# A change to a kernel

A Trainium2 kernel in raw Bass. Each change is traced through the code before it is run; then its result is given, and at the end why.

## The inputs

From the reference program:

~~~python
D_MODEL = 2048
BATCH = 1
SEQ = 256
DEPTH = 2
N_A_LAYERS = DEPTH // 2
N_B_LAYERS = DEPTH - N_A_LAYERS
RMS_EPS = 1e-6
L2_EPS = 1e-6
NEG_INF = -1e30
FORCE_SCORE = 1e4
GDN_QK_HEADS = 16
GDN_V_HEADS = 32
GDN_HEAD_DIM = 128
GDN_QK_DIM = GDN_QK_HEADS * GDN_HEAD_DIM
GDN_V_DIM = GDN_V_HEADS * GDN_HEAD_DIM
GDN_CONV_DIM = 2 * GDN_QK_DIM + GDN_V_DIM
GDN_CONV = 4
GDN_CHUNK = 64
GDN_IN_DIM = GDN_CONV_DIM + GDN_V_DIM + 2 * GDN_V_HEADS
NSA_HEADS = 16
NSA_KV_GROUPS = 4
NSA_HEADS_PER_GROUP = NSA_HEADS // NSA_KV_GROUPS
NSA_HEAD_DIM = 128
NSA_Q_DIM = NSA_HEADS * NSA_HEAD_DIM
NSA_IN_DIM = NSA_Q_DIM + 3 * NSA_HEADS
NSA_KV_DIM = 6 * NSA_KV_GROUPS * NSA_HEAD_DIM
CMP_BLOCK = 32
CMP_STRIDE = 16
CMP_HIDDEN = 256
SEL_BLOCK = 64
SEL_COUNT = 16
WINDOW = 512
Q_BLOCK = 128
SEL_RATIO = SEL_BLOCK // CMP_STRIDE
SEL_OVERLAP_W = (1.0, 2.0, 2.0, 2.0, 1.0)
FFN_HIDDEN = -(-8 * D_MODEL // (3 * 256)) * 256
kernel_name = "yoco_gdn_nsa_hybrid"
~~~

The reference program's inputs, by name, type and shape:

~~~text
x: float32 [1, 256, 2048]
mixer_norm_g: float32 [2, 2048]
ffn_norm_g: float32 [2, 2048]
ffn_w_gate_up: float32 [2, 2048, 11264]
ffn_w_down: float32 [2, 5632, 2048]
gdn_w_in: float32 [1, 2048, 12352]
gdn_conv_w: float32 [1, 4, 8192]
gdn_a_log: float32 [1, 32]
gdn_dt_bias: float32 [1, 32]
gdn_out_norm_g: float32 [1, 128]
gdn_w_out: float32 [1, 4096, 2048]
kv_norm_g: float32 [2048]
kv_w: float32 [2048, 3072]
cmp_pos: float32 [32, 128]
cmp_w1_k: float32 [4096, 256]
cmp_w2_k: float32 [256, 128]
cmp_w1_v: float32 [4096, 256]
cmp_w2_v: float32 [256, 128]
nsa_w_in: float32 [1, 2048, 2096]
nsa_w_out: float32 [1, 2048, 2048]
final_norm_g: float32 [2048]
~~~

## The kernel

This version passes the check below. Parts that the changes do not touch are left out, as marked.

~~~python
import concourse.bass as bass
from concourse import mybir
from contextlib import ExitStack
P = 128
SEQ, DM = 256, 2048
NT = SEQ // P
KT = DM // P
COLS = 512
CHK = 4
CHUNK = CHK * COLS
PIECE = CHUNK // 2
WS = 4
HEADS = 32
GROUPS = 8
FFN_H = 5632
FBLK = FFN_H // COLS
KVG = 4
CB = 15
CMPB = 32
EPS = 1e-6
RAWS = 4
LEVELS, QUADS = 6, 4
STEP_UPS = LEVELS + 1
C_GDN = 16 * GROUPS
C_FFN = 12 * FBLK
C_KV, C_CMP, C_ATT = 24, 8, 32
B_FFN0 = C_GDN
B_KV = B_FFN0 + C_FFN
B_CMP = B_KV + C_KV
B_ATT = B_CMP + C_CMP
B_FFN1 = B_ATT + C_ATT
CHUNKS = B_FFN1 + C_FFN
FFN_PIECE = {"11": 0, "21": 1, "13": 0, "24": 0, "pa": 2, "pb": 3}
FFN_ORDER = 4 * ["11 21 13 24 pa pb"]
FFN_OPS = [(kind, j, 4 * j + FFN_PIECE[kind]) for j in range(4) for kind in FFN_ORDER[j].split()] +     [("d", n, 16 + n) for n in range(8)]
# ... lines 36 to 41 stand in the diff
def surplus(o):
    return MORE * ((o >= O_KV - 8) + (o >= O_END - 8))
K_ID, K_TRI, K_ONE = [P * i for i in range(3)]
K_EPS = 3 * P
K_NH = K_EPS + 1
K_EARLY = 3 * P + 16
K_CAP, K_STRT, K_M1, K_M1T, K_LV = [K_EARLY + P * i for i in range(5)]
K_I32 = K_LV + QUADS * 32
K_C1 = K_I32 + 32
K_D1 = K_C1 + 32
K_D0 = K_D1 + P
K_CD = K_D1 + 2 * P
K_CV = K_CD + NT * CB
K_SL = K_CV + NT * CB
K_END = K_SL + 16
A_CONV, A_GAIN = 0, GROUPS * 32
A_ALOG = A_GAIN + 5 * KT
A_DT = A_ALOG + HEADS
A_ONG = A_DT + HEADS
A_POS = A_ONG + 1
A_END = A_POS + CMPB
GW = 36
AW = 28
PREP, SOLVE, OUT, ONCE = "prep", "solve", "out", "once"
# ... lines 66 to 74 left out
    if it not in GDN_PIECES:
# ... lines 76 to 86 left out
    for it in sorted(GDN_PIECES):
# ... lines 88 to 96 left out
def gdn_acc(it, part, n):
    return ACCS.get((it, part, n), 0) if isinstance(it, int) and it in GDN_PIECES else GDN_ACC.get(part, 0)
# ... lines 99 to 102 left out
def gdn_table(which, text):
    return sorted([(int(hs), name, GDN_PAIR.get(name), which) for hs, *names in (line.split() for line in
# ... lines 105 to 246 left out
def gdn_steps(it, hs):
    table = {0: FIRST_STEPS, 1: SOLVE_1 + PREP_1, LATE_Z: SOLVE_7 + PREP_7, GROUPS: LAST_STEPS,
             GROUPS + 1: []}.get(it) if isinstance(it, int) else None
# ... lines 250 to 252 left out
def att_run(part, g, lo=0, hi=8):
    return [(part, g, n) for n in range(lo, hi)]
# ... lines 255 to 263 left out
def att_table(text):
    return [(int(at), name, ATT_PAIR.get(name)) for at, *names in (line.split() for line in text.strip().split("\n"))
# ... lines 266 to 281 left out
def att_steps(it, at):
    table = {0: ATT_ONCE, KVG + 1: []}.get(it, ATT_CHAIN)
    return [(name, p, it if name == "q_t" or it == 0 else it - 1) for s, name, p in table
            if s == at and not (name == "q_t" and it == KVG)]
class Phase:
    def __init__(self, start, lists, lo=0, hi=0, body=()):
        self.start, self.lo, self.hi = dict(start), lo, hi
        self.per = {k: sum(q == k for q, _ in body) for k in start}
        self.base, self.index = {}, {}
        n = dict(start)
        its = sorted([i for i in lists if i < lo]) + (["body"] if hi > lo else []) + sorted(i for i in lists if i >= hi)
        for i in its:
            self.base[i] = dict(n)
# ... lines 295 to 299 left out
            times = hi - lo if i == "body" else 1
            n = {k: n[k] + times * seen[k] for k in n}
        self.end = n
    def before(self, name, it):
        key = it if isinstance(it, int) and it in self.base else "body"
        pair, at = self.index[key][name]
        value = self.base[key][pair] + at
        return value if key != "body" else (it - self.lo) * self.per[pair] + value
    def after(self, name, it):
        return self.before(name, it) + 1
def gdn_uses(it):
    uses, slots = [], gdn_slots(it)
    key = it if it in (0, 1, LATE_Z, GROUPS, GROUPS + 1) else None
    for hs in range(32):
        part, n = slots.get(hs, (None, 0))
# ... lines 315 to 318 left out
        uses += [(f"x{p}", m) for m, p, _ in gdn_steps(key, hs) if p is not None]
# ... lines 320 to 327 left out
    for at in range(16):
# ... lines 329 to 347 left out
FFN0 = Phase(NORM1.end, {0: ffn_uses(True, False), FBLK - 1: ffn_uses(True, True), FBLK: ffn_uses(False, True)}, 1, FBLK - 1,
# ... lines 349 to 355 left out
FFN1 = Phase(NORM4.end, {0: ffn_uses(True, False), FBLK - 1: ffn_uses(True, True), FBLK: ffn_uses(False, True)}, 1, FBLK - 1,
             ffn_uses(True, True))
class Chain:
    def __init__(self, eng, semaphore):
        self.eng, self.sem, self.n, self.seen = eng, semaphore, 0, 0
    def link(self, instruction):
        instruction.then_inc(self.sem, 1)
        self.n, self.seen = self.n + 1, self.seen + 1
        self.eng.wait_ge(self.sem, self.n)
    def loop(self, lo, hi, per, body):
        base = self.n
        with self.eng.Fori(lo, hi) as it:
            self.n, self.seen = (it - lo) * per + base, 0
            body(it)
            assert self.seen == per, (self.seen, per)
        self.n = base + (hi - lo) * per
def build(nc, stream, consts, params, tails, w2, gfin, x, xt, out):
    f32, f32r = mybir.dt.float32, mybir.dt.float32r
    ALU, ACT, AX = mybir.AluOpType, mybir.ActivationFunctionType, mybir.AxisListType
    MUL, ADD, SUB = ALU.mult, ALU.add, ALU.subtract
# ... lines 376 to 379 left out
    rows_dram = nc.dram_tensor("gdn_rows", (GROUPS, 1024), f32, kind="Internal").ap()
    def sb(name, shape, dt=f32):
        return ctx.enter_context(nc.sbuf_tensor(name, shape, dt))
    def sem(name):
        return ctx.enter_context(nc.semaphore(name))
    def psum(name):
        return ctx.enter_context(nc.psum_tensor(name, [P, NT * COLS], f32))
    with ctx:
        RAW = sb("RAW", [P, RAWS, PIECE])
        W_HI, W_LO = (sb(n, [P, WS, PIECE], f32r) for n in ("W_HI", "W_LO"))
        X_HI, X_LO = (sb(n, [P, KT * SEQ], f32r) for n in ("X_HI", "X_LO"))
# ... lines 391 to 400 left out
        def w(off, n):
            return WORK[:, off:off + n]
# ... lines 403 to 412 left out
            c = r if c is None else c
            return units(ap)[32 * r:32 * r + 32, :, 32 * c:32 * c + 32]
        def band(ap, r, n=32):
            return units(ap)[32 * r:32 * r + n, :, :]
        def odd(ap):
            return ap.rearrange("p u (a two n) -> p u a two n", two=2, n=32)[:, :, :, 1, :]
        def every(at, n=8):
            return K[:, at:at + P].unsqueeze(1).broadcast_to([P, n, P])
        ident, tri, ones = K[:, K_ID:K_ID + P], K[:, K_TRI:K_TRI + P], K[:, K_ONE:K_ONE + P]
        ong_col = PRM[:, A_ONG:A_ONG + 1]
        eps_col, minus_half = K[:, K_EPS:K_EPS + 1], K[:, K_NH:K_NH + 8]
        sumsq_c, rstd_c, rstd_q = SM[:, 0:2], SM[:, 2:4], SM[:, 4:6]
        osum_c, ors_c = SM[:, 8:16], SM[:, 16:24]
        tokraw = w(0, 1024)
        cin = WORK[:, 1024:1024 + 4 * 259].rearrange("p (b n) -> p b n", n=259)
        VN, QK1 = sb("VN", [P, 1024]), sb("QK1", [P, 512])
        vin = [VN[:, u * P:(u + 1) * P] for u in range(8)]
        cq, cv, qkn, vb, E, ES, N, AT, UF, zs = [w(2064 + 1024 * i, 1024) for i in range(10)]
        S, kd = w(2064 + 10240, 512), w(2064 + 10752, 512)
        tailraw = w(7 * 1024, 1024)
        XT = w(2064, KT * SEQ)
        junk = w(8 * 1024, DM)
        sg, hid = w(0, 1024), w(1024, 1024)
# ... lines 436 to 441 stand in the diff
        b0 = 4672
        tkv, kvT = [w(b0, 1024), w(b0 + 1024, 1024)], [w(b0 + 2048, 1024), w(b0 + 3072, 1024)]
        KV_TO = {0: kvT[0], 1: kvT[1], 2: kT[0], 4: kT[1]}
        XP, hc, hcT = w(b0 + 4096, 2048), w(b0 + 6144, 512), w(b0 + 6656, 256)
        w2s, tailraw2 = w(b0 + 7168, 512), w(b0 + 7680, KT * 64)
        qtok, qT, sm1_a, p1T, oacc, tmpo = [w(b0 + 1024 * i, 1024) for i in range(6)]
        sm0_a, p0T = w(b0 + 6144, 512), w(b0 + 6656, 512)
        sm1, sm0 = (sm1_a, VN[:, :]), (sm0_a, QK1[:, :])
        pcT = WORK[0:CB, b0 + 7168:b0 + 8192]
        scc, scb, small = w(b0 + 8192, 120), w(b0 + 8320, 120), w(b0 + 8448, 64)
        gsig = w(b0 + 8512, 96)
        hn = tiles2(w(8 * 1024, NT * DM))
        gfs = w(2 * 1024, DM)
        fin_junk, fin_parts = w(4 * 1024, NT * DM), SM[:, 8:16]
        (in_head, in_const, in_masks, sm_zero, x_first, tail_in, w2_in, fin_in, pad_zero, hi_ready, lo_ready, w_used, x_hi, sumsq, rstd, tail_hi, tail_lo,
         gate_abs, gate_exp, gate_ea, gate_ln, gate_g, gate_cum, gate_fac, rows_out, rows_in, conv_done, silu_done, sq_done, rb_done,
         qkn_done, qk1_done, cw_ready, gp_ready, dif_done, exp_done, n_ready, n_hi, n_strict, tu_fill, tu_ready, nc_done, nm_done, u_turned, u_ready, osq_done, osum_done,
         ors_done, o_scaled, act_hi, xp_done, xp_hi, xp_lo, mx_done, p_exp, sc_max, sc_exp, pc_ready,
         att_done, fin_mean, y_dve, y_act, out_done, dve_chain, pool_chain,
         t_done, m1_out, mix, silu_f, hid_done, z_step, z_hi, z_lo, act_lo) = (sem(n) for n in (
             "in_head in_const in_masks sm_zero x_first tail_in w2_in fin_in pad_zero hi_ready lo_ready w_used x_hi sumsq rstd tail_hi tail_lo "
             "gate_abs gate_exp gate_ea gate_ln gate_g gate_cum gate_fac rows_out rows_in conv_done silu_done sq_done rb_done "
             "qkn_done qk1_done cw_ready gp_ready dif_done exp_done n_ready n_hi n_strict tu_fill tu_ready nc_done nm_done u_turned u_ready osq_done osum_done "
             "ors_done o_scaled act_hi xp_done xp_hi xp_lo mx_done p_exp sc_max sc_exp pc_ready "
             "att_done fin_mean y_dve y_act out_done dve_chain pool_chain "
# ... lines 467 to 473 stand in the diff
        side_out = [sem(f"side_out{i}") for i in range(2)]
        def wait_past(eng, semaphore, n):
            if not (isinstance(n, int) and n == 0):
                eng.wait_ge(semaphore, n)
        def gdn_c(it):
            counts = {n: len(gdn_slots(n)) for n in range(GROUPS + 2)}
            return sum(counts[n] for n in range(it)) if isinstance(it, int) else it * 32 + (counts[0] + counts[1] - 64)
        def gdn_pieces(it):
            slots = gdn_slots(it if isinstance(it, int) else 2)
            return {hs: (*slots[hs], h) for h, hs in enumerate(sorted(slots))}
        def gdn_act(g):
            return (B_HI, B_LO) if isinstance(g, int) and g == GROUPS - 2 else (A_HI, A_LO)
        def gdn_done(eng, name, it):
            eng.wait_ge(side_out[GDN_PAIR[name]], GDN.after(name, it))
        def ffn_c(ob, it):
# ... lines 489 to 494 stand in the diff
            last = isinstance(it, int) and it == FBLK - 1
            return (("d", e - 32, e - 32) if last else FFN_OPS[e - 32]), 1
        def att_act(g):
            return (TR, UR) if g % 2 else (A_HI, A_LO)
        def att_last(g):
            return O_ATT + 1 + [p for it in ATT_PIECES for p in it].index(("out", g, 7))
        def raw_piece(h):
            return RAW[:, h % RAWS, :]
        def products(pe, c, h, acc, hi, lo, first, last, base=0):
            pe.wait_ge(lo_ready, c + (h + 1))
            for q in range(2):
                for t in range(NT):
                    dst = ACC[acc][:, t * COLS:(t + 1) * COLS]
                    at = (base + 2 * (h % 2) + q) * SEQ + t * P
                    wh, wl = (b[:, h % WS, q * COLS:(q + 1) * COLS] for b in (W_HI, W_LO))
                    nc.tensor.matmul(dst, hi[:, at:at + P], wh, start=first and h % 2 == 0 and q == 0, stop=False)
                    nc.tensor.matmul(dst, hi[:, at:at + P], wl, start=False, stop=False)
                    m = nc.tensor.matmul(dst, lo[:, at:at + P], wh, start=False, stop=last and h % 2 == 1 and q == 1)
            m.then_inc(w_used, 1)
        def turn(pairs, p):
            for to, src in pairs:
                m = nc.tensor.transpose(SIDE[p][:, to:to + P], src, ident)
            m.then_inc(side_full[p], 1)
# ... lines 518 to 567 left out
        def gdn_step_tensor(pe, name, p, g, it):
# ... lines 569 to 572 left out
            kind, lv = name[0], int(name[1:]) if name[1:].isdigit() else None
# ... lines 574 to 615 left out
            elif kind == "y":
# ... lines 617 to 628 left out
            elif kind == "t":
# ... lines 630 to 672 left out
        def gdn_tensor(pe, it):
            c, pieces = gdn_c(it), gdn_pieces(it)
            first, last = (isinstance(it, int) and it == n for n in (0, GROUPS + 1))
            for hs in range(32):
                part, n, h = pieces.get(hs, (None, 0, 0))
# ... lines 678 to 696 left out
        def three(dst, hi, lo, wh, wl, start, stop):
            nc.tensor.matmul(dst, hi, wh, start=start, stop=False)
            nc.tensor.matmul(dst, hi, wl, start=False, stop=False)
            return nc.tensor.matmul(dst, lo, wh, start=False, stop=stop)
        def up_products(pe, c, e):
            kind, j, _ = FFN_OPS[e]
            pe.wait_ge(lo_ready, c + (e + 1))
            m1, m6, m7, m5 = (ACC[i][:, k * COLS:(k + 1) * COLS] for i in range(2) for k in range(2))
            c11, c12, c21, c22 = (SIDE[1 - i][:, k * COLS:(k + 1) * COLS] for i in range(2) for k in range(2))
            kt = 4 * j + (2 if kind[0] == "p" else 0)
# ... lines 707 to 712 left out
            todo = {"11": [(m1, a11, 0, f, l), (c12, z3, 1, f, False)],
# ... lines 714 to 718 left out
                    "pb": [(c12, a11, 0, False, l), (c22, a21, 0, False, l), (c11, a12, 1, False, l),
                           (c21, a22, 1, False, l)]}[kind]
            for dst, (hi, lo), half, start, stop in todo:
                wh, wl = (b[:, e % WS, half * COLS:(half + 1) * COLS] for b in (W_HI, W_LO))
                m = three(dst, hi, lo, wh, wl, start, stop)
            m.then_inc(w_used, 1)
        def ffn_tensor(pe, ph, ob, norm, it, nxt):
            c = ffn_c(ob, it)
            first = isinstance(it, int) and it == 0
            final_ = isinstance(it, int) and it == FBLK
# ... lines 729 to 743 left out
            for k in range(0 if first else 4):
                pe.wait_ge(acc_out[k % 2], ph.before(f"down{k}", it))
                if k == 0:
                    pe.wait_ge(act_lo, it + (FBLK if ph is FFN1 else 0))
                if k == 3 and not final_:
                    pe.wait_ge(hid_done, it + (FBLK - 1 if ph is FFN1 else 0))
# ... lines 750 to 773 left out
        def compress_tensor(pe):
            for kv in range(2):
                pe.wait_ge(xp_lo, kv + 1)
                pe.wait_ge(acc_out[kv], CMP.before(f"hid{kv}", 0))
                for k in range(8):
                    h = 8 * kv + k
                    pe.wait_ge(lo_ready, O_CMP + h + 1)
# ... lines 781 to 787 left out
                    m.then_inc(w_used, 1)
# ... lines 789 to 873 left out
            for at in range(16):
                if at < len(pieces):
                    part, g, n = pieces[at]
                    h, k = ATT_BASE[it] + at, n // 2
                    if part == "q":
                        if n == 0:
                            pe.wait_ge(acc_out[g % 2], ATTN.before(f"q{g}", g))
                        if n % 2 == 0 and g == 0:
                            pe.wait_ge(side_out[k % 2], NORM3.after(f"norm{k}", 0))
                        products(pe, O_ATT, h, g % 2, X_HI, X_LO, k == 0, k == 3, 4 * k)
                    else:
                        if n % 2 == 0:
                            pe.wait_ge(acc_out[k % 2], ATTN.before(f"out{g}{k}", it))
                        if n == 0:
                            pe.wait_ge(side_out[0], ATTN.after(f"o_t{g}", g + 1))
                        products(pe, O_ATT, h, k % 2, *att_act(g), True, True)
                        if n % 2 and k and g == KVG - 1:
                            norm_tensor(pe, NORM4, k - 1, ((k - 1) % 2, ATTN.after(f"out{g}{k - 1}", it)))
                for name, p, g in att_steps(it, at):
                    att_step_tensor(pe, name, p, g, it)
            if it == KVG + 1:
                norm_tensor(pe, NORM4, 3, (1, ATTN.after(f"out{KVG - 1}3", it)))
        def split_hi(act, c, h):
# ... lines 897 to 903 stand in the diff
        def take_out(act, p, n, dst, src=None, func=ACT.Copy, **more):
            act.wait_ge(side_full[p], n)
            nc.scalar.activation(dst, SIDE[p][:, :] if src is None else src, func, **more).then_inc(side_out[p], 1)
        def stripe_out(acc, dst, scale, func=ACT.Copy):
            for t in range(NT):
                i = nc.scalar.activation(dst[:, t * COLS:(t + 1) * COLS], ACC[acc][:, t * COLS:(t + 1) * COLS], func,
                                         scale=scale[:, t:t + 1])
            i.then_inc(acc_out[acc], 1)
        def norm_scalar(act, norm, nth, r, gain):
            act.wait_ge(side_full[r % 2], norm.after(f"norm{r}", 0))
            for q in range(4):
                kt = 4 * r + q
                i = nc.scalar.activation(X_HI[:, kt * SEQ:(kt + 1) * SEQ], SIDE[r % 2][:, q * SEQ:(q + 1) * SEQ],
                                         ACT.Copy, scale=PRM[:, A_GAIN + gain * KT + kt:A_GAIN + gain * KT + kt + 1])
            i.then_inc(x_hi, 1)
        def first_scalar(act, r):
            act.wait_ge(xt_in[r], 16)
            for kt in range(4 * r, 4 * r + 4):
                at = slice(kt * SEQ, (kt + 1) * SEQ)
                i = nc.scalar.activation(X_HI[:, at], XT[:, at], ACT.Copy, scale=PRM[:, A_GAIN + kt:A_GAIN + kt + 1])
            i.then_inc(x_hi, 1)
        def squares(act, nth, ready, to):
            for p in range(2):
# ... lines 927 to 934 left out
        def act_in_scalar(act, p, n, used, gain=1.0, to=None):
            act.wait_ge(w_used, used)
# ... lines 937 to 940 left out
        def tail_scalar(act, nth, raw):
            act.wait_ge(tail_in, 16 * nth + 16)
            for half, buf in enumerate((A_HI, A_LO)):
                i = nc.scalar.activation(pairs64(buf)[:, :, 0, :], units(raw[:, half * 512:half * 512 + 512], 64), ACT.Copy)
            i.then_inc(tail_hi, 1)
        def gdn_step_scalar(act, name, p, g, it, used):
            n = GDN.after(name, it) if p is not None else None
            kind, lv = (name[0], int(name[1:])) if name[1:].isdigit() else (name, None)
# ... lines 949 to 1024 left out
            elif kind == "y":
# ... lines 1026 to 1036 left out
            elif kind == "t" and lv >= QUADS:
# ... lines 1038 to 1046 left out
            elif kind == "u":
# ... lines 1048 to 1071 left out
        def gdn_scalar(act, it):
# ... lines 1073 to 1078 left out
            for hs in range(32):
                part, n, h = pieces.get(hs, (None, 0, 0))
# ... lines 1081 to 1084 left out
                if part in ("qk", "v", "z") and n == 7:
                    act.wait_ge(w_used, c + (h + 1))
# ... lines 1087 to 1089 left out
                        wait_past(act, o_scaled, LATE_Z if isinstance(it, int) and it == GROUPS else it)
                        stripe_out(gdn_acc(it, part, n), zs, rstd_c, ACT.Silu)
                    else:
                        stripe_out(gdn_acc(it, part, n), tokraw, rstd_c)
                if part == "out" and n % 2 and n > 1 and last:
                    norm_scalar(act, NORM1, 1, n // 2 - 1, 1)
                for name, p, w_ in gdn_steps(it, hs):
                    gdn_step_scalar(act, name, p, it - 1 if w_ == SOLVE else it, it, a_free)
                if part:
                    split_hi(act, c, h + WS)
            if last:
                norm_scalar(act, NORM1, 1, 3, 1)
                squares(act, 1, GDN.end, [junk, junk])
        def stripe_squares(act, ph, k):
            act.wait_ge(acc_out[k % 2], ph.after(f"down{k}", FBLK))
            for t in range(NT):
                nc.scalar.activation(fin_junk[:, (2 * k + t) * COLS:(2 * k + t + 1) * COLS],
                                     H[:, t, k * COLS:(k + 1) * COLS], ACT.Square,
                                     accum_out=fin_parts[:, 4 * t + k:4 * t + k + 1]).then_inc(sumsq, 1)
        def ffn_hi(act, ph, base, ob, it, e):
            (kind, j, piece), wrap = ffn_ahead(it, e)
            act.wait_ge(w_used, ffn_c(ob, it) + (e + 1 - WS))
            dst = W_HI[:, e % WS, :]
            if kind in ("13", "24"):
# ... lines 1114 to 1121 stand in the diff
        def sums_done(ph, it, wrap):
            return it * 12 + (12 * (wrap - 1) + (12 * (FBLK - 1) if ph is FFN1 else 0))
        def gate_out(act, buf, t):
            nc.scalar.activation(sg[:, t * COLS:(t + 1) * COLS].rearrange("p (h n) -> p h n", h=2),
                                 buf.rearrange("p (h two n) -> p h two n", h=2, two=2)[:, :, 0, :], ACT.Silu,
                                 scale=rstd_c[:, t:t + 1]).then_inc(silu_f, 1)
        def ffn_scalar(act, ph, base, ob, it, nrm, nxt):
            c = ffn_c(ob, it)
            first, final_ = (isinstance(it, int) and it == n for n in (0, FBLK))
            late = FBLK - 1 if ph is FFN1 else 0
            for k in range(8 if first else 0):
                for half in range(2):
                    h = 2 * k + half
                    if h + WS < 16:
                        split_hi(act, c, h + WS)
                    else:
                        ffn_hi(act, ph, base, ob, 1, h + WS - 16)
                if k == 3:
                    act.wait_ge(w_used, c + 8)
                    act.wait_ge(acc_out[1], ph.before("up", it))
                    act.wait_ge(rstd, nrm)
                    stripe_out(0, sg, rstd_c, ACT.Silu)
                if k == 4:
# ... lines 1145 to 1147 left out
            for e in range(0 if first or final_ else 24):
                if e == 20:
                    act.wait_ge(w_used, c + 19)
                    nc.scalar.activation(c_add[:, 0:COLS], ACC[0][:, 0:COLS], ACT.Copy).then_inc(m1_out, 1)
                ffn_hi(act, ph, base, ob, it, e + WS)
            for k in range(0 if first else 4):
# ... lines 1154 to 1159 left out
                for half in range(2):
# ... lines 1161 to 1163 left out
                    else:
                        ffn_hi(act, ph, base, ob, it, e + WS)
# ... lines 1166 to 1169 left out
            if not final_:
                if first:
                    take_out(act, 0, ph.after("hid_t", it), hid_t)
                act.wait_ge(w_used, c + (16 if first else 32))
# ... lines 1174 to 1184 left out
        def kv_scalar(act):
            act.wait_ge(rstd, 3)
            for s in range(6):
# ... lines 1188 to 1194 left out
                act.wait_ge(w_used, O_KV + 8 * s + 8)
# ... lines 1196 to 1198 left out
        def blocks_hi(act, kv):
            act.wait_ge(w_used, O_CMP - (0 if kv else 4))
# ... lines 1201 to 1204 left out
        def compress_scalar(act):
            blocks_hi(act, 1)
            for kv in range(2):
                for k in range(8):
                    split_hi(act, O_CMP, 8 * kv + k + WS)
                act.wait_ge(w_used, O_CMP + 8 * kv + 8)
# ... lines 1211 to 1252 left out
        def att_scalar(act, it):
            pieces = ATT_PIECES[it]
            for at in range(16):
                part, g, n = pieces[at] if at < len(pieces) else (None, 0, 0)
                if part == "q" and n == 7:
                    act.wait_ge(w_used, O_ATT + ATT_BASE[it] + at + 1)
# ... lines 1259 to 1268 left out
        def split_lo(dve, c, h):
# ... lines 1270 to 1272 left out
            nc.vector.tensor_tensor(W_LO[:, h % WS, :], raw_piece(h), W_HI[:, h % WS, :].bitcast(f32),
                                    SUB).then_inc(lo_ready, 1)
        def first_vector(dve, r):
            dve.wait_ge(x_hi, r + 1)
            for kt in range(4 * r, 4 * r + 4):
                at = slice(kt * SEQ, (kt + 1) * SEQ)
                i = nc.vector.scalar_tensor_tensor(X_LO[:, at], XT[:, at], PRM[:, A_GAIN + kt:A_GAIN + kt + 1],
                                                   X_HI[:, at].bitcast(f32), MUL, SUB)
            i.then_inc(x_first, 1)
        def norm_vector(dve, norm, nth, r, gain):
            dve.wait_ge(x_hi, 4 * nth + r + 1)
            for q in range(4):
                kt = 4 * r + q
                at = slice(kt * SEQ, (kt + 1) * SEQ)
                i = nc.vector.scalar_tensor_tensor(X_LO[:, at], SIDE[r % 2][:, q * SEQ:(q + 1) * SEQ],
                                                   PRM[:, A_GAIN + gain * KT + kt:A_GAIN + gain * KT + kt + 1],
                                                   X_HI[:, at].bitcast(f32), MUL, SUB)
            i.then_inc(side_out[r % 2], 1)
        def add_to_h(dve, n, acc, stripe):
            dve.wait_ge(w_used, n)
            dst = H[:, :, stripe * COLS:(stripe + 1) * COLS]
            nc.vector.tensor_tensor(dst, dst, tiles2(ACC[acc][:, :]), ADD).then_inc(acc_out[acc], 1)
        def act_in_vector(dve, p, nth, gain=None, to=None):
            dve.wait_ge(act_hi, nth)
            to_hi, to_lo = to or (A_HI, A_LO)
            hi = to_hi[:, :].bitcast(f32)
            if gain is None:
                i = nc.vector.tensor_tensor(to_lo[:, :], SIDE[p][:, :], hi, SUB)
            else:
                i = nc.vector.scalar_tensor_tensor(to_lo[:, :], SIDE[p][:, :], gain, hi, MUL, SUB)
            i.then_inc(side_out[p], 1)
        def tail_vector(dve, nth, raw):
            dve.wait_ge(tail_hi, nth + 1)
            for half, buf in enumerate((A_HI, A_LO)):
                i = nc.vector.tensor_tensor(pairs64(buf)[:, :, 1, :], units(raw[:, half * 512:half * 512 + 512], 64),
                                            pairs64(buf)[:, :, 0, :].bitcast(f32), SUB)
# ... lines 1309 to 1315 left out
        def conv(link, dst, nth, blocks, taps):
            for tap in taps:
                for b in blocks:
                    wc = CW[:, 16 * nth + 4 * b + tap:16 * nth + 4 * b + tap + 1]
                    d, src = dst[:, b * SEQ:(b + 1) * SEQ], cin[:, b, tap:tap + SEQ]
                    i = nc.vector.scalar_tensor_tensor(d, src, wc, d, MUL, ADD)
# ... lines 1322 to 1344 left out
        def gates2_vector(dve, link, n):
# ... lines 1346 to 1351 left out
            nc.vector.tensor_tensor(kdx, gcl[:, 64:96], gcl[:, 0:32], SUB).then_inc(gate_cum, 1)
# ... lines 1353 to 1363 left out
        def gdn_step_vector(dve, link, name, p, g, it):
            n = GDN.after(name, it) if p is not None else None
            kind, lv = (name[0], int(name[1:])) if name[1:].isdigit() else (name, None)
# ... lines 1367 to 1383 left out
            elif name == "dif":
                dve.wait_ge(rows_in, (g + 1) * 16)
                dve.wait_ge(gp_ready, g + 1)
                for u in range(8):
                    part = E[:, u * P:(u + 1) * P]
                    i = nc.vector.scalar_tensor_tensor(part, part, GP[:, 16 + u:17 + u], K[:, K_CAP:K_CAP + P],
                                                       SUB, ALU.min)
# ... lines 1391 to 1394 left out
            elif name == "kkqk":
# ... lines 1396 to 1398 left out
                for of, buf in ((1, N), (0, AT)):
                    src = pairs[:, :, of, :].unsqueeze(2).broadcast_to([P, 4, 2, P])
                    i = nc.vector.tensor_tensor(buf.rearrange("p (a b n) -> p a b n", b=2, n=P), src, e4, MUL)
# ... lines 1402 to 1428 left out
            elif kind == "t" and lv < QUADS:
                dve.wait_ge(side_full[p], n)
                for r in range(4):
                    part, w_ = (quad(buf, *at).rearrange("p u (a two n) -> p u a two n", two=2, n=2 << lv)[:, :, :, 0, :]
                                for buf, at in ((TR[:, :], (r, r)), (side[:, :], (0, r))))
                    i = nc.vector.tensor_tensor(part, part.bitcast(f32), w_, SUB)
                i.then_inc(side_out[p], 1)
            elif kind == "u":
# ... lines 1437 to 1440 left out
                for r, c in {4: ((1, 0), (3, 2)), 5: ((2, 0), (2, 1), (3, 0), (3, 1))}.get(lv, ()):
                    i = nc.vector.transpose(quad(UF, c, r), quad(t_, r, c))
                i.then_inc(u_turned, 1)
            elif name == "nw":
                dve.wait_ge(side_full[p], n)
                dve.wait_ge(u_ready, g * STEP_UPS + STEP_UPS)
                link(nc.vector.scalar_tensor_tensor(UF, TR[:, :].bitcast(f32), -1.0, side[:, :], MUL, SUB))
# ... lines 1448 to 1471 left out
                dve.wait_ge(ors_done, g + 1)
                nc.vector.tensor_tensor(units(ES), units(ES), each(ors_c), MUL).then_inc(o_scaled, 1)
            elif name == "o_t":
                act_in_vector(dve, p, g + 1, ong_col, to=gdn_act(g))
        def gdn_vector(dve, link, it):
            c, pieces = gdn_c(it), gdn_pieces(it)
            first, last = (isinstance(it, int) and it == n for n in (0, GROUPS + 1))
            for hs in range(32):
                part, n, h = pieces.get(hs, (None, 0, 0))
                if first and hs == 5:
                    dve.wait_ge(in_const, 16)
                    tail_vector(dve, 0, tailraw)
                if part in ("out", "old") and n % 2:
                    add_to_h(dve, c + (h + 1), gdn_acc(it, part, n), n // 2)
                    if part == "out" and n > 1 and last:
                        norm_vector(dve, NORM1, 1, n // 2 - 1, 1)
                for name, p, w_ in gdn_steps(it, hs):
                    gdn_step_vector(dve, link, name, p, it - 1 if w_ == SOLVE else it, it)
                if part:
                    split_lo(dve, c, h + WS)
            if last:
                norm_vector(dve, NORM1, 1, 3, 1)
        def ffn_lo(dve, ph, base, ob, it, e):
# ... lines 1495 to 1505 stand in the diff
        def weight_sum(dve, ph, base, ob, it, e, n):
# ... lines 1507 to 1519 stand in the diff
                dve.wait_ge(t_done, done + n)
                a = (t13 if n == 1 else t24)[:, 0:COLS]
                b = (b11_22 if n == 1 else b12_21)[:, COLS:2 * COLS]
                i = nc.vector.tensor_tensor(t24[:, (n - 1) * COLS:n * COLS], a, b, ADD)
            i.then_inc(t_done, 1)
        def token_sums(dve, ph, norm, nth, k):
            n = 4 * nth
            x4 = x_sum.rearrange("p (j a n) -> p a j n", j=4, a=4)
            a11, a21, a12, a22 = (x4[:, i] for i in range(4))
            z5, z7, z6, z3 = (z_sum[:, i * COLS:(i + 1) * COLS].rearrange("p (j n) -> p j n", j=4) for i in range(4))
            if k == 2:
                for r in range(2):
                    dve.wait_ge(side_out[r], norm.after(f"norm{2 + r}", 0))
                hi, lo = (b[:, :].rearrange("p (j a n) -> p j a n", j=4, a=2)[:, :, 0, :] for b in (X_HI, X_LO))
                nc.vector.tensor_tensor(x_sum.rearrange("p (j n) -> p j n", j=4), hi.bitcast(f32), lo.bitcast(f32),
                                        ADD).then_inc(z_step, 1)
            elif k == 3:
                dve.wait_ge(z_step, n + 1)
                nc.vector.tensor_tensor(z5, a21, a22, SUB).then_inc(z_step, 1)
                nc.vector.tensor_tensor(z7, a11, a21, SUB)
                dve.wait_ge(z_step, n + 2)
                nc.vector.tensor_tensor(z6, a11, z5, SUB).then_inc(z_step, 1)
                dve.wait_ge(z_step, n + 3)
                nc.vector.tensor_tensor(z3, a12, z6, SUB).then_inc(z_step, 1)
            elif k == 4:
                for i in range(2):
                    dve.wait_ge(z_hi, 2 * nth + i + 1)
                    nc.vector.tensor_tensor(Z_LO[i][:, :], z_sum[:, i * 1024:(i + 1) * 1024],
                                            Z_HI[i][:, :].bitcast(f32), SUB).then_inc(z_lo, 1)
        def ffn_vector(dve, ph, base, ob, norm, it, hi0, nxt, link=None):
            c = ffn_c(ob, it)
            first, final_ = (isinstance(it, int) and it == n for n in (0, FBLK))
            nth = 1 if ph is FFN1 else 0
            late = (FBLK - 1) * nth
            for k in range(8 if first else 0):
                token_sums(dve, ph, norm, nth, k)
                if k == 7:
                    dve.wait_ge(acc_out[0], ph.after("gate", it))
                    dve.wait_ge(w_used, c + 16)
# ... lines 1559 to 1563 left out
                for half in range(2):
                    h = 2 * k + half
                    if h + WS < 16:
                        split_lo(dve, c, h + WS)
                        for n in range(2):
                            if h + WS + 2 - n == 16:
                                weight_sum(dve, ph, base, ob, 1, 0, n)
                    else:
                        ffn_lo(dve, ph, base, ob, 1, h + WS - 16)
            def hid_lo():
                dve.wait_ge(act_hi, it + hi0)
                nc.vector.tensor_tensor(A_LO[:, :], hid_t, A_HI[:, :].bitcast(f32), SUB).then_inc(act_lo, 1)
            if final_:
                hid_lo()
            for e in range(0 if first or final_ else 24):
                if e == 20:
                    hid_lo()
                if e == 22:
                    dve.wait_ge(w_used, c + 22)
                    dve.wait_ge(m1_out, it + late)
                    nc.vector.tensor_tensor(dif, ACC[0][:, COLS:2 * COLS], c_add[:, 0:COLS], SUB).then_inc(acc_out[0], 1)
                ffn_lo(dve, ph, base, ob, it, e + WS)
                if e == 22:
                    m7, m5 = ACC[1][:, 0:COLS], ACC[1][:, COLS:2 * COLS]
                    dve.wait_ge(acc_out[0], ph.after("m16", it))
                    nc.vector.tensor_tensor(c_add[:, 1024:1024 + COLS], m7, dif, SUB).then_inc(mix, 1)
                    nc.vector.tensor_tensor(c_add[:, COLS:1024], m5, dif, ADD)
                    dve.wait_ge(mix, it + late)
                    nc.vector.tensor_tensor(c_add[:, 1024 + COLS:2048], m5, c_add[:, 1024:1024 + COLS],
                                            SUB).then_inc(acc_out[1], 1)
            for k in range(0 if first else 4):
                if k == 0 and not final_:
                    dve.wait_ge(acc_out[1], ph.after("m57", it))
                    dve.wait_ge(w_used, c + 24)
# ... lines 1598 to 1607 left out
                for half in range(2):
# ... lines 1609 to 1613 left out
                    else:
                        ffn_lo(dve, ph, base, ob, it, e + WS)
                if final_ and nxt and k:
                    norm_vector(dve, nxt[0], nxt[1], k - 1, nxt[2])
                if final_ and not nxt:
                    if k == 0:
                        dve.wait_ge(fin_in, 16)
                    dve.wait_ge(acc_out[k % 2], ph.after(f"down{k}", FBLK))
# ... lines 1622 to 1637 left out
        def blocks_vector(dve, kv):
            src = kvT[kv].rearrange("p (g n r) -> p g n r", g=KVG, r=16)
            dst = XP[:, 0:CMPB * 60].rearrange("p (h r g n) -> p h r g n", h=2, g=KVG, n=CB)
            for half in range(2):
                for gq in range(KVG):
                    tok = src[:, gq, half:half + CB, :].rearrange("p n r -> p r n")
# ... lines 1644 to 1654 left out
        def blocks_rest(dve, kv):
            dve.wait_ge(xp_hi, kv + 1)
            for half, dst in enumerate((X_HI, X_LO)):
                part = pairs60(dst, kv)
                i = nc.vector.tensor_tensor(part[:, :, 1, :], units(XP[:, half * 960:half * 960 + 960], 60),
                                            part[:, :, 0, :].bitcast(f32), SUB)
# ... lines 1661 to 1676 left out
        def att_step_vector(dve, link, name, p, g, it):
            n = ATTN.after(f"{name}{g}", it) if p is not None else None
            b = "ab".find(name[-1])
            if name == "gates_f":
# ... lines 1681 to 1684 left out
                for t in range(NT):
                    for br in range(3):
                        src = gsig[:, t * 48 + br * 16:t * 48 + br * 16 + 16].rearrange("p (g h) -> p g h", h=4)
                        nc.vector.tensor_copy(gv[:, :, br * 8 + t * 4:br * 8 + t * 4 + 4], src)
# ... lines 1689 to 1719 left out
            elif name == "scc":
                dve.wait_ge(side_out[1], ATTN.after(f"sc0a{g}", it))
                link(nc.vector.reduce_max(cmx, units(scc, CB), axis=AX.X))
                nc.vector.tensor_tensor(units(scc, CB), units(scc, CB), each(cmx, 8, CB), SUB).then_inc(sc_max, 1)
# ... lines 1724 to 1734 left out
            elif name == "o_t":
                act_in_vector(dve, p, g + (GROUPS + FBLK + 1), to=att_act(g))
# ... lines 1737 to 1761 left out
        def _(sp):
            def load_xt(r):
                cols = slice(4 * r * SEQ, 4 * (r + 1) * SEQ)
                sp.dma_start(XT[:, cols], xt[:, cols]).then_inc(xt_in[r], 16)
            def load_piece(chunk, k):
                at = k % 2 * PIECE
                sp.dma_start(RAW[:, k % RAWS, :], stream[chunk][:, at:at + PIECE]).then_inc(raw_full[k % RAWS], 16)
            sp.dma_start(PRM[:, :], params).then_inc(in_head, 16)
            load_xt(0)
            load_piece(0, 0)
            load_piece(0, 1)
            load_xt(1)
            load_piece(1, 2)
            load_piece(1, 3)
            load_xt(2)
            load_xt(3)
            for t in range(NT):
                sp.dma_start(H[:, t, :], x[t * P:(t + 1) * P, :]).then_inc(x_in[t], 16)
            sp.dma_start(K[:, 0:K_EARLY], consts[:, 0:K_EARLY]).then_inc(in_const, 16)
            sp.dma_start(tailraw, tails[:, 0:KT * 64]).then_inc(tail_in, 16)
            for k in range(RAWS):
                sp.wait_ge(lo_ready, k + 1)
                load_piece(2 + k // 2, RAWS + k)
            sp.dma_start(K[:, K_EARLY:], consts[:, K_EARLY:]).then_inc(in_masks, 16)
            def feed(first, end, more=0):
                with sp.Fori(2 * first // RAWS, 2 * end // RAWS) as i:
                    for k in range(RAWS):
# ... lines 1789 to 1812 stand in the diff
                sp.dma_start(out[0:P, cols], hn[:, 0, cols]).then_inc(out_done, 16)
                sp.wait_ge(y_act, half + 1)
                sp.dma_start(out[P:SEQ, cols], hn[:, 1, cols]).then_inc(out_done, 16)
            sp.wait_ge(out_done, 16 * 4)
        @block.tensor
        def _(pe):
            gdn_tensor(pe, 0)
            pe.wait_ge(pad_zero, 1)
            gdn_tensor(pe, 1)
            with pe.Fori(2, LATE_Z) as it:
                gdn_tensor(pe, it)
            gdn_tensor(pe, LATE_Z)
            gdn_tensor(pe, GROUPS)
            gdn_tensor(pe, GROUPS + 1)
            ffn_tensor(pe, FFN0, O_FFN0, NORM1, 0, None)
            pe.wait_ge(z_lo, 2)
            with pe.Fori(1, FBLK - 1) as it:
                ffn_tensor(pe, FFN0, O_FFN0, NORM1, it, None)
            ffn_tensor(pe, FFN0, O_FFN0, NORM1, FBLK - 1, None)
            ffn_tensor(pe, FFN0, O_FFN0, NORM1, FBLK, NORM2)
            kv_tensor(pe)
            compress_tensor(pe)
            for r in range(4):
                norm_tensor(pe, NORM3, r, None)
            for it in range(KVG + 2):
                att_tensor(pe, it)
            ffn_tensor(pe, FFN1, O_FFN1, NORM4, 0, None)
            pe.wait_ge(z_lo, 4)
            with pe.Fori(1, FBLK - 1) as it:
                ffn_tensor(pe, FFN1, O_FFN1, NORM4, it, None)
            ffn_tensor(pe, FFN1, O_FFN1, NORM4, FBLK - 1, None)
            ffn_tensor(pe, FFN1, O_FFN1, NORM4, FBLK, None)
        @block.scalar
        def _(act):
# ... lines 1847 to 1855 left out
            with act.Fori(2, LATE_Z) as it:
# ... lines 1857 to 1861 left out
            with act.Fori(1, FBLK - 1) as it:
                ffn_scalar(act, FFN0, B_FFN0, O_FFN0, it, 2, None)
            ffn_scalar(act, FFN0, B_FFN0, O_FFN0, FBLK - 1, 2, None)
            ffn_scalar(act, FFN0, B_FFN0, O_FFN0, FBLK, 2, (NORM2, 2, 2))
# ... lines 1866 to 1872 left out
            ffn_scalar(act, FFN1, B_FFN1, O_FFN1, 0, 4, None)
            with act.Fori(1, FBLK - 1) as it:
                ffn_scalar(act, FFN1, B_FFN1, O_FFN1, it, 4, None)
            ffn_scalar(act, FFN1, B_FFN1, O_FFN1, FBLK - 1, 4, None)
            ffn_scalar(act, FFN1, B_FFN1, O_FFN1, FBLK, 4, None)
        @block.vector
        def _(dve):
# ... lines 1880 to 1896 left out
            with dve.Fori(1, FBLK - 1) as it:
                ffn_vector(dve, FFN0, B_FFN0, O_FFN0, NORM1, it, GROUPS, None)
            ffn_vector(dve, FFN0, B_FFN0, O_FFN0, NORM1, FBLK - 1, GROUPS, None)
            ffn_vector(dve, FFN0, B_FFN0, O_FFN0, NORM1, FBLK, GROUPS, (NORM2, 2, 2))
# ... lines 1901 to 1907 left out
            done = GROUPS + FBLK + KVG
            ffn_vector(dve, FFN1, B_FFN1, O_FFN1, NORM4, 0, done, None)
            with dve.Fori(1, FBLK - 1) as it:
                ffn_vector(dve, FFN1, B_FFN1, O_FFN1, NORM4, it, done, None)
            ffn_vector(dve, FFN1, B_FFN1, O_FFN1, NORM4, FBLK - 1, done, None)
            ffn_vector(dve, FFN1, B_FFN1, O_FFN1, NORM4, FBLK, done, None, chain.link)
        @block.gpsimd
        def _(pool):
# ... lines 1916 to 1918 left out
            with pool.Fori(1, GROUPS + 1) as it:
# ... lines 1920 to 1955 left out
def layout(inputs):
# ... lines 1957 to 1962 left out
    stream = np.empty((CHUNKS, P, CHUNK), np.float32)
    at = 0
    def put(parts):
        nonlocal at
        for q in parts:
            stream[at] = q
# ... lines 1969 to 1971 left out
    for it in range(GROUPS + 2):
# ... lines 1973 to 1984 left out
    def ffn(l):
        gu, dn = inputs["ffn_w_gate_up"][l], inputs["ffn_w_down"][l]
        for j in range(FBLK + 1):
# ... lines 1988 to 1991 left out
            elif j < FBLK:
# ... lines 1993 to 2005 left out
    for part, g, n in (piece for it in ATT_PIECES for piece in it if piece[2] % 2 == 0):
        put(chunked(nin, [2 * n], g * COLS) if part == "q" else chunked(nout, [4 * g], n // 2 * COLS))
    ffn(1)
    assert at == CHUNKS
# ... lines 2010 to 2031 left out
    return {"stream": stream, "consts": constants(), "params": prm, "tails": f(tails), "w2": f(w2), "gfin": f(gfin),
            "x": f(inputs["x"][0]),
            "xt": f(inputs["x"][0].T.reshape(KT, P, SEQ).transpose(1, 0, 2).reshape(P, -1))}
def kernel(**inputs):
# ... lines 2036 to 2040 left out
    args = [nc.dram_tensor(k, a.shape, mybir.dt.float32, kind="ExternalInput").ap() for k, a in arrays.items()]
    out = nc.dram_tensor("out", (SEQ, DM), mybir.dt.float32, kind="ExternalOutput").ap()
# ... lines 2043 to 2045 left out
~~~

## The check

Each version is built for the chip and then run in the instruction-level simulator with its race detector on. The run must end, and the outputs must be finite and agree with the reference within bounds. A version can fail by a data race, a semaphore race, a deadlock, NaN or inf, wrong values, a read of memory that it has not written, or a refusal by the build. The simulator fills memory that was never written with NaN and refuses most reads of bytes that still belong to an earlier tile. The race detector takes semaphore waits and drains, with what follows from them, as order. Queue order serves between TensorE's matmuls and transposes, except in the row-tile case below; on another engine it does not order a compute instruction's write after an earlier compute instruction's read, whatever the distance. It also counts as data races, when nothing orders them, two engines on one PSUM bank and 32-partition quadrant, reads included; two matmuls from different row tiles of one tiling mode into one bank and quadrant; and two Pool instructions in which different Q7 cores both read or both write the same 16 partitions, the cores being counted from each operand's start partition. A wait on an engine's compute instruction covers its earlier compute instructions. Most reads of SBUF or PSUM bytes last written under another tensor's name are refused, padding included.

## Change 1, to the kernel above

~~~diff
--- before.py
+++ after.py
@@ -36,6 +36,7 @@
 FFN_AT = {op[:2]: e for e, op in enumerate(FFN_OPS)}
 RAW_FREE = [FFN_AT[kind, j] for j in range(4) for kind in ("11", "21", "pa", "pb")] + [24 + n for n in range(8)]
 MORE = 8 * (FBLK - 1)
+RING = 6
 O_FFN0 = 2 * B_FFN0
 O_KV, O_CMP, O_ATT, O_FFN1 = [2 * b + MORE for b in (B_KV, B_CMP, B_ATT, B_FFN1)]
 O_END = 2 * CHUNKS + 2 * MORE
@@ -436,6 +437,7 @@
         t13, t24, c_add, dif, c_sum = w(4096, 1024), w(5120, 1024), w(8192, 2048), w(7168, 512), w(10240, 2048)
         hid_t, z_sum, x_sum = w(12288, 1024), w(6144, 2048), w(10240, 2048)
         Z_HI, Z_LO = (TR, UR), (NR, YQ)
+        raw_more = [w(2048, 1024), w(3072, 1024)]
         kcT, vc = w(0, 64), WORK[0:CB, 64:576]
         kT = [w(576, 1024), w(1600, 1024)]
         vS = [w(2624, 1024), w(3648, 1024)]
@@ -467,7 +469,7 @@
              "t_done m1_out mix silu_f hid_done z_step z_hi z_lo act_lo").split())
         x_in = [sem(f"x_in{i}") for i in range(NT)]
         xt_in = [sem(f"xt_in{i}") for i in range(4)]
-        raw_full = [sem(f"raw_full{i}") for i in range(RAWS)]
+        raw_full = [sem(f"raw_full{i}") for i in range(RING)]
         acc_out = [sem(f"acc_out{i}") for i in range(2)]
         side_full = [sem(f"side_full{i}") for i in range(2)]
         c_out = [sem(f"c_out{i}") for i in range(NT)]
@@ -489,6 +491,16 @@
             return {0: ob, FBLK: ob + 32 * FBLK - 40}[it] if isinstance(it, int) and it in (0, FBLK) else it * 32 + (ob - 16)
         def ffn_raw(base, it):
             return it * 24 + (2 * base - 8)
+        def raw_at(base, it, wrap, kind, piece):
+            if kind == "d" and wrap:
+                tile, sem_, n = raw_piece(piece), raw_full[piece % RAWS], 4 * (FBLK - 1) + piece // RAWS + 1
+                return tile, sem_, 16 * n + ffn_loads(base)
+            s = piece % RING
+            tile = RAW[:, s, :] if s < RAWS else raw_more[s - RAWS]
+            n = it * 64 + (64 * (wrap - 1) + 16 * (piece // RING + 1))
+            return tile, raw_full[s], n + (ffn_loads(base) if s < RAWS else 64 * (FBLK - 1) * (base == B_FFN1))
+        def ffn_loads(base):
+            return (2 * base + 16) * (16 // RAWS) - (64 // RAWS * 2 * (FBLK - 1) * (RING - RAWS) if base == B_FFN1 else 0)
         def ffn_ahead(it, e):
             if e < 32:
                 return FFN_OPS[e], 0
@@ -897,7 +909,7 @@
             if isinstance(c, int) and c + h >= O_END:
                 return
             more = surplus(c + h) if isinstance(c, int) else 0
-            act.wait_ge(raw_full[h % RAWS], (c - more if more else c) * (16 // RAWS) + 16 * (h // RAWS + 1))
+            act.wait_ge(raw_full[h % RAWS], (c - 2 * more if more else c) * (16 // RAWS) + 16 * (h // RAWS + 1))
             if not (isinstance(c, int) and c + h < WS):
                 act.wait_ge(w_used, c + (h + 1 - WS))
             nc.scalar.activation(W_HI[:, h % WS, :], raw_piece(h), ACT.Copy).then_inc(hi_ready, 1)
@@ -1114,8 +1126,8 @@
                 act.wait_ge(t_done, sums_done(ph, it, wrap) + (3 * j + (1 if kind == "13" else 3)))
                 src = t13 if kind == "13" else t24
             else:
-                act.wait_ge(raw_full[piece % RAWS], (ffn_raw(base, it) + 24 * wrap) * (16 // RAWS) + 16 * (piece // RAWS + 1))
-                src = raw_piece(piece)
+                src, full, n = raw_at(base, it, wrap, kind, piece)
+                act.wait_ge(full, n)
                 if kind == "21":
                     dst, src = dst[:, 0:COLS], src[:, COLS:2 * COLS]
             nc.scalar.activation(dst, src, ACT.Copy).then_inc(hi_ready, 1)
@@ -1495,11 +1507,11 @@
             (kind, j, piece), wrap = ffn_ahead(it, e)
             dve.wait_ge(hi_ready, ffn_c(ob, it) + (e + 1))
             hi, lo = W_HI[:, e % WS, :].bitcast(f32), W_LO[:, e % WS, :]
+            raw = raw_at(base, it, wrap, kind, piece)[0]
             if kind == "21":
-                nc.vector.tensor_tensor(lo[:, 0:COLS], raw_piece(piece)[:, COLS:2 * COLS], hi[:, 0:COLS],
-                                        SUB).then_inc(lo_ready, 1)
+                nc.vector.tensor_tensor(lo[:, 0:COLS], raw[:, COLS:2 * COLS], hi[:, 0:COLS], SUB).then_inc(lo_ready, 1)
             else:
-                src = {"13": t13, "24": t24}.get(kind, raw_piece(piece))
+                src = {"13": t13, "24": t24}.get(kind, raw)
                 nc.vector.tensor_tensor(lo, src, hi, SUB).then_inc(lo_ready, 1)
             for n in range(3):
                 weight_sum(dve, ph, base, ob, it, e + 2 - n, n)
@@ -1507,13 +1519,13 @@
             (kind, j, piece), wrap = ffn_ahead(it, e)
             if kind != "11":
                 return
-            b11_22, b12_21 = raw_piece(piece), raw_piece(piece + 1)
+            b11_22, b12_21 = (raw_at(base, it, wrap, kind, p)[0] for p in (piece, piece + 1))
             done = sums_done(ph, it, wrap) + 3 * j
             if n < 2:
                 dve.wait_ge(lo_ready, ffn_c(ob, it) + (e - 3 + n))
             if n == 0:
                 for p in (piece, piece + 1):
-                    dve.wait_ge(raw_full[p % RAWS], (ffn_raw(base, it) + 24 * wrap) * (16 // RAWS) + 16 * (p // RAWS + 1))
+                    dve.wait_ge(*raw_at(base, it, wrap, kind, p)[1:])
                 i = nc.vector.tensor_tensor(tiles2(t13), tiles2(b11_22),
                                             b12_21[:, 0:COLS].unsqueeze(1).broadcast_to([P, 2, COLS]), ADD)
             else:
@@ -1789,24 +1801,30 @@
                         sp.wait_ge(lo_ready, i * RAWS + (k - RAWS + 1 + more))
                         load_piece(i * (RAWS // 2) + k // 2, k)
             def feed_ffn(base, ob):
-                def next_piece(it, p):
-                    sp.wait_ge(lo_ready, ffn_c(ob, it) + (RAW_FREE[p - RAWS] + 1 if p >= RAWS else p - RAWS + 1))
-                    load_piece(it * 12 + (base - 4 + p // 2), p)
-                with sp.Fori(1, FBLK) as it:
+                def next_piece(it, p, free):
+                    tile, full, _ = raw_at(base, 1, 0, "", p)
+                    sp.wait_ge(lo_ready, ffn_c(ob, it) + free)
+                    at = p % 2 * PIECE
+                    sp.dma_start(tile, stream[it * 12 + (base - 4 + p // 2)][:, at:at + PIECE]).then_inc(full, 16)
+                free = [p - RING + 1 for p in range(RING)] + [RAW_FREE[p] + 1 for p in range(24 - RING)]
+                for p in range(24):
+                    next_piece(1, p, p - RAWS + 1 if p < RAWS else free[p])
+                with sp.Fori(2, FBLK) as it:
                     for p in range(24):
-                        next_piece(it, p)
+                        next_piece(it, p, free[p])
+                for p in range(8):
+                    sp.wait_ge(lo_ready, ffn_c(ob, FBLK) + 24 + (free[p] if p < RAWS else p - RAWS + 1))
+                    load_piece(base + C_FFN - 4 + p // 2, p)
             feed(RAWS, B_FFN0 + 8)
             feed_ffn(B_FFN0, O_FFN0)
-            feed(B_KV - 4, B_KV + 8, MORE)
+            feed(B_KV, B_KV + 8, MORE)
             sp.wait_ge(w_used, O_KV)
             sp.wait_ge(sumsq, 6)
             sp.dma_start(w2s, w2).then_inc(w2_in, 16)
             sp.dma_start(tailraw2, tails[:, KT * 64:]).then_inc(tail_in, 16)
             feed(B_KV + 8, B_FFN1 + 8, MORE)
-            sp.wait_ge(w_used, O_FFN1)
+            feed_ffn(B_FFN1, O_FFN1)
             sp.dma_start(gfs, gfin).then_inc(fin_in, 16)
-            feed_ffn(B_FFN1, O_FFN1)
-            feed(CHUNKS - 4, CHUNKS, 2 * MORE)
             for half in range(2):
                 cols = slice(half * 1024, (half + 1) * 1024)
                 sp.wait_ge(y_dve, half + 1)
~~~

### Trace

**Step 1. The hunks, in order.**
- `RING = 6`: a new constant.
- `raw_more`: two 1024-word pieces at WORK 2048..4095.
- `raw_full`: six semaphores instead of four.
- `raw_at`, `ffn_loads`: new tile, semaphore and count for an FFN piece.
- `split_hi`: subtracts `2 * more` instead of `more`.
- `ffn_hi`, `weight_sum`: take tile and wait from `raw_at`; `ffn_lo` takes only the tile.
- `feed_ffn`: pieces go round six slots, and the last 8 "d" pieces go to slots 0..3.
- The `feed` ranges shrink, `w_used` before `gfs` is dropped, and the `gfs` load moves behind `feed_ffn(B_FFN1, O_FFN1)`.

**Step 2. Constants.**
FBLK = 11, MORE = 80, B_FFN0 = 128, B_KV = 260, B_FFN1 = 324, CHUNKS = 456. O_FFN0 = 256, O_KV = 600, O_FFN1 = 728, O_END = 1072. Each FFN has 8 chunks of gate and up ("the gate" below), ten trips of 12 chunks (24 pieces) and 4 last chunks.

**Step 3. Are the new tiles free in WORK?**
During an FFN, `sg` and `hid` hold 0..2047 and `t13` begins at 4096, so 2048..4095 is not named by the printed FFN tiles. Earlier owners are `cin` (to 2059), `cq`, `cv` and `XT` before FFN0, and `kT[1]` and `vS` before FFN1. The first load there, p = 4 of trip 1, waits for `lo_ready >= ob + 16 - 1`. That is fifteen split pieces into the gate, behind the GDN or attention work on the vector queue, with `hi_ready` and `w_used` behind those splits. The tile is [P, 1024], equal to PIECE, and it is written under WORK's own name. `gfs` also lies at 2048..4095. Its load is now behind a wait for `lo_ready >= 1072 - 32 + 24 + 4 = 1068`, past every trip-10 read of `raw_more`. That closes it, and makes the dropped `w_used` wait unnecessary for these bytes.

**Step 4. Are slots released only after the last read?**
Piece p uses slot p % 6. For p >= 6 the wait is `RAW_FREE[p - 6] + 1`. Piece 4j is freed at "11" (e = 6j): its other reader, `weight_sum` n = 0 and 1, is issued before that split. Piece 4j+1 is freed at "21" (e = 6j+1), after `weight_sum` n = 2. For p < 6 on trip 2 on, the wait is `ffn_c(it) + p - 5`. Slot p last held piece 18 + p, which is op 26 + p of the previous trip, with count `ffn_c(it) - 32 + 27 + p`, the same number. On trip 1, p = 0 waits ob + 13, the split of gate piece 12, which held slot 0. The last "d" pieces 0..3 again wait for pieces 18..21. Releases agree.

**Step 5. Can the feeder starve a reader?**
`weight_sum` n = 0 for j+1 runs after the split of e = 6j+4 (count 6j+5) and needs piece 4j+5, whose load waits for count 6j. At the wrap it runs after e = 30, and piece 1 of the next trip waits for 28 of 32. No cycle appears here.

**Step 6. Counts for FFN0.**
Before the ring, 2·136 = 272 pieces have gone to four slots: 68 each, 1088. `ffn_loads(128)` = (256 + 16)·4 = 1088. Trip 1, piece 0: 1·64 − 64 + 16 + 1088 = 1104, the 69th load. Trip 10, piece 18: 640 − 64 + 64 + 1088 = 1728, the 108th. Last "d" piece 0: (4·10 + 1)·16 + 1088 = 1744, the 109th. Slots 4 and 5 count from 0. All agree.

**Step 7. `split_hi` after FFN0.**
Slots 0..3 take 4 loads a trip while `lo_ready` advances 32, so the surplus is 16 a trip, 160 in all, which is 2·MORE. Op O_KV: (600 − 160)·4 + 16 = 1776. Real count: 1088 + 640 + two "d" loads (32) = 1760, and the next one makes 1776. Agreed. `feed(B_KV, B_KV + 8, MORE)` starts at i = 130 with wait 520 − 3 + 80 = 597, the split of d4 in slot 0. Agreed.

**Step 8. Counts for FFN1.**
When FFN1's gate has been loaded, slots 0..3 hold real counts of: all 664 pieces spread over four slots (166 each) less two loads for each of ten FFN0 trips, 146 loads, 2336. `split_hi` for gate piece 15 confirms it: (728 − 160)·4 + 64 = 2336.

The new function gives `(2 * 324 + 16) * 4` = 2656, less `64 // RAWS * 2 * (FBLK - 1) * (RING - RAWS)` = 16·2·10·2 = 640, so 2016. Is the subtraction 320 or 640? Uniform spreading gives 6 loads a trip, the ring 4; two loads of 16 over ten trips make 320. The factor `RING - RAWS` counts the two again. The base is 320 too low, twenty loads.

**Step 9. What that does.**
FFN1 trip 1, op 0 ("11", piece 0, slot 0): `ffn_hi` waits `raw_full[0] >= 2016 + 16 = 2032`. The semaphore reaches 2336 when gate piece 12 lands, so the wait is already met. The DMA of piece 0 into RAW slot 0 is issued only after `lo_ready >= 728 + 13`, and lands at 2352. The scalar read's other wait is `w_used >= ob + 13`, which says nothing of that DMA's landing. By the Trainium skill's DMA page, only the full semaphore increment shows that a DMA's data has landed.

The vector engine's `weight_sum` n = 0 waits on the same low values, 2032 on slots 0 and 1, and reads both tiles. Its `lo_ready` waits concern vector splits only. Nothing orders the DMA write before either read. Trips 2 to 5 wait at most 2016 + 320 = 2336 and are equally void. Later trips lag five trips, and the wrapped "d" pieces wait for 2672 where 2992 is due.

**Step 10. Remaining places.**
Slots 4 and 5 in FFN1 add 64·10 = 640, which is FFN0's forty loads; correct. `split_hi` for the last d4: (1064 − 320)·4 + 32 = 3008, and the real count is 2336 + 640 + 32 = 3008, so it is correct and disagrees with `ffn_loads`. The final trip's exact branch is left out. The low waits are satisfied early, so they cannot hang, and thresholds on a monotone count are no semaphore race.

**Step 11. Weighing.**
FFN0 and everything up to FFN1's gate count correctly. In FFN1 the first up pieces in slots 0..3 are read with no order behind their DMA. This holds on every schedule for a detector that goes by semaphores. Wrong values would follow from stale weights, but the unordered access is met first. The forecast is a data race on RAW between the feeding DMA and the scalar or vector read at FFN1's first trip.

Verdict before the run: it fails with a data race (chance of passing: 3 in 100).

### Result

The version failed with a data race.

~~~text
RaceCondition: Single-core race (core 0)
READ(RAW) without proper synchronization with prior op WRITE(RAW) that updates raw_full0 to 2352, but this READ only waited on raw_full0 >= 2336. The prior op is SDMA packets on HWDGE queue of SP (qSPDynamicHW) engines 0,1,2,3,4,5,6,7,8,9,10,11,12,13,14,15 (#676 on engine 0).
Prior Instruction I-503 :  SP DMACopy wait:S[lo_ready]>=741 out=[dt.float32@RAW_set:[[4096, 128], [1, 1024]]] in=[dt.float32@stream_set+87031808:[[2048, 128], [1, 1024]]] queue=qSPDynamicHW mode=Copy oob_is_err=True cce_op=AluOpType.bypass single_packet=False ant_dge_precooked=True  update:S[raw_full0]+=16
Current Instruction I-13159 : DVE TensorTensor wait:S[raw_full1]>=2032 out=[dt.float32@WORK_set+4096:[[13696, 128], [1, 1024]]] in=[dt.float32@RAW_set:[[4096, 128], [1, 1024]], dt.float32@RAW_set+1024:[[4096, 128], [0, 2], [1, 512]]] op=AluOpType.add  update:S[t_done]++1
~~~

## Trying a fix

Steps 8 and 9 found this: I-503 is the load behind `lo_ready` 741 that brings `raw_full0` to 2352, yet I-13159, `weight_sum`, waits for only 2032 on `raw_full1`; 2336 is inherited order. `ffn_loads` must subtract 320, so its spare factor 2 goes.

~~~diff
--- before.py
+++ after.py
@@ -501,5 +501,5 @@
             return tile, raw_full[s], n + (ffn_loads(base) if s < RAWS else 64 * (FBLK - 1) * (base == B_FFN1))
         def ffn_loads(base):
-            return (2 * base + 16) * (16 // RAWS) - (64 // RAWS * 2 * (FBLK - 1) * (RING - RAWS) if base == B_FFN1 else 0)
+            return (2 * base + 16) * (16 // RAWS) - (64 // RAWS * (FBLK - 1) * (RING - RAWS) if base == B_FFN1 else 0)
         def ffn_ahead(it, e):
             if e < 32:
~~~

The base becomes 2656 - 320 = 2336. Piece 0 of trip 1 then waits for 2352, the wrapped piece 0 for 2992, and `split_hi` for the last d4 follows with 3008. All three equal the real load counts, so neither starvation nor early reading remains there. Both users of `raw_at` are mended. The remaining risk is a later fault in the left-out final lines or in the reuse of WORK 2048..4095 by `raw_more` and `gfs`, which the first race could hide. Chance of passing: 90 in 100.

The patched version passed the check.

The run confirms that the corrected base cures the fault: the readers now wait for the loads really issued, and the ring of six slots is kept whole, with nothing given up. "Both users of `raw_at` are mended" is off: four printed functions call it, of which `ffn_hi` and `weight_sum` take its count. The moved `gfs` load and the slot releases passed only together with the rest, and the patched version was not run on a chip.

## Why change 1 failed

The deciding rule is on the Trainium skill's DMA page: only the full increment shows that a DMA's data has landed, so a chip could read old weights too (not run). Before the change `ffn_raw` protected these reads: every piece went round four slots, six loads a slot and trip in both FFNs, so its threshold counted every load issued.

The trace in hindsight. Step 8 decided it by recounting the base and naming the doubled factor, and step 9 followed it to the read that the message reports; both hold. Step 10 left the final trip's exact branch open as left out. Its ground that thresholds on a monotone count are no semaphore race is too wide: an increment that a wait did not count, but that can fill its count, races with it when it is ordered neither after the wait nor after the counted increments. With the void waits, the release of a slot need no longer show that its earlier load has landed; the run stopped at the data race. The pass of the patched version, which differs only in `ffn_loads`, shows that the slot releases, the `split_hi` surplus and the moved `gfs` load hold together under the check.

To carry over. When a change makes some buffers take fewer loads per trip, recount each semaphore threshold in a later phase against the loads really issued; a base that is too low makes the wait void for the load it is meant for and, when nothing else orders them, leaves the DMA unordered with its readers.
